# Transformer layers with modulated attention, routed experts, windowed attention and feed-forward

A Trainium2 kernel in Tile, and a series of changes to it. Each change is traced through the code, then its result is given.

`Ring` streams weight chunks from HBM into SBUF slots with `nc.sync.dma_start`; `take` hands a chunk to its consumer, and `done` gives the slot back so that `pump` loads the next chunk at once. Large products are split into high and low parts and summed on the tensor engine by the three matmuls of `mm3`, with the vector and scalar engines splitting, normalising and emptying PSUM. The two halves of `x` first hold the sums of the later `ada` chunks, which `ada_sum` reduces into `mod`; then `x` is reloaded from `A["x"]` and becomes the residual. The routed experts gather tokens by one-hot products and add their outputs into `x`, with an overflow loop for experts above `SLOTS` tokens, and a second layer with windowed attention and a feed-forward follows. Semaphores generated from the recorded reads and writes of each buffer order the engines and the DMAs.

## The inputs

The reference program's inputs, by name, type and shape:

~~~text
x: float32 [1, 256, 1024]
c: float32 [1, 1024]
ctx: float32 [1, 256, 1024]
c_ctx: float32 [1024]
w_ada: float32 [1, 1024, 6144]
b_ada: float32 [1, 6144]
attn_norm_w: float32 [1, 1024]
w_in: float32 [1, 1024, 1984]
q_norm_w: float32 [1, 256]
kv_norm_w: float32 [1, 128]
w_uq: float32 [1, 256, 768]
w_ukv: float32 [1, 128, 1024]
lambda_q1: float32 [1, 64]
lambda_k1: float32 [1, 64]
lambda_q2: float32 [1, 64]
lambda_k2: float32 [1, 64]
subln_w: float32 [1, 128]
w_out: float32 [1, 1024, 1024]
ffn_norm_w: float32 [1, 1024]
router_w: float32 [1, 1024, 32]
router_b: float32 [1, 32]
w1: float32 [1, 32, 1024, 2048]
b1: float32 [1, 32, 2048]
w2: float32 [1, 32, 1024, 1024]
b2: float32 [1, 32, 1024]
final_norm_w: float32 [1024]
p_2: float32 [1, 1, 256, 256]
w_in_2: float32 [1, 1024, 1280]
w_pool_2: float32 [1, 4, 128, 128]
pool_scale_2: float32 [1, 512]
attn_sinks_2: float32 [1, 8]
w_out_2: float32 [1, 1024, 1024]
ln1_g_2: float32 [1, 1024]
ln1_b_2: float32 [1, 1024]
w_ff1_2: float32 [1, 1024, 4096]
w_ff2_2: float32 [1, 4096, 1024]
ln2_g_2: float32 [1, 1024]
ln2_b_2: float32 [1, 1024]
w_ple_2: float32 [1, 256, 1024]
w_ple_gate_2: float32 [1, 1024, 1024]
b_ple_gate_2: float32 [1, 1024]
~~~

## The kernel

This version passes the check below. Parts that the changes do not touch are left out, as marked.

~~~python
import math
from collections import deque
from contextlib import ExitStack
import numpy as np
import concourse.bass as bass
import concourse.tile as tile
from concourse import mybir
F32 = mybir.dt.float32
F32R = mybir.dt.float32r
BF16 = mybir.dt.bfloat16
I32 = mybir.dt.int32
U32 = mybir.dt.uint32
AF = mybir.ActivationFunctionType
OP = mybir.AluOpType
AX = mybir.AxisListType
PSUM = bass.MemoryType.PSUM
D = 1024
KT = 8
NE = 32
SLOTS = 64
EB = 2
WB = 7
TAIL = 5
NL = 5
R1, R2, R3, R4 = 5, 0, 4, 6
EPS = 1e-6
LN_EPS = 1e-5
ALPHA = 2.0 ** 0.25
DIFF_SCALE = 64 ** -0.5
MLA_SCALE = 192 ** -0.5
LAM_INIT = 0.8 - 0.6 * math.exp(-0.0)
SLOPES = [2.0 ** (-(h + 1)) for h in range(8)]
LAST = ("win2", "wout2", "ff1", "ff2", "gate")
WIN = ("cq", "dq0", "dq1", "dk0", "dk1", "dv0", "dv1")
EARLY = ("cq", "kr", "dk0")
PROJ = ("dv0", "u", "dq0", "dk1", "dq1", "dv1")
REST = {"u": 4, "dq0": 4, "dk1": 4, "dq1": 4}
C_ID, C_TRI, C_IOTA, C_COS, C_SIN, C_ALIBI, C_IO32, C_SEL, C_N = 0, 128, 256, 384, 512, 640, 896, 928, 960
def shape_constants():
    kc = np.zeros((128, C_N), np.float32)
    p = np.arange(128)
    kc[:, C_ID:C_ID + 128] = np.eye(128)
    kc[:, C_TRI:C_TRI + 128] = (p[:, None] < p[None, :])
    kc[:, C_IOTA:C_IOTA + 128] = (p % SLOTS)[None, :]
    n = 256
    row = np.repeat(np.arange(n // 64, dtype=np.float32), 64)
    col = np.tile(np.arange(64, dtype=np.float32), n // 64)
    inv = np.float32(10000.0) ** (-np.arange(16, dtype=np.float32) / np.float32(16))
    ang = np.stack([row[:, None] * inv, col[:, None] * inv], axis=1).astype(np.float32)
    cos, sin = np.cos(ang), np.sin(ang)
    c64 = np.stack([cos, cos], axis=2).reshape(n, 64)
    s64 = np.stack([-sin, sin], axis=2).reshape(n, 64)
    for t in range(2):
        kc[:, C_COS + 64 * t:C_COS + 64 * t + 64] = c64[128 * t:128 * t + 128]
        kc[:, C_SIN + 64 * t:C_SIN + 64 * t + 64] = s64[128 * t:128 * t + 128]
    dist = p[:, None] + 128 - np.arange(256)[None, :]
    kc[:, C_ALIBI:C_ALIBI + 256] = np.where((dist >= 0) & (dist < 128), -dist, -1e30)
    kc[:, C_IO32:C_IO32 + 32] = np.arange(32)[None, :]
    kc[:, C_SEL:C_SEL + 32] = (p[:, None] % 32 == np.arange(32)[None, :])
    pool = np.zeros((128, 4, 384), np.float32)
    for g, w in enumerate((2, 4, 8, 16)):
        a = np.zeros((256, 256), np.float64)
        for t in range(256):
            lo = max(t + 1 - w, 0)
            a[t, lo:t + 1] = 1.0 / (t + 1 - lo)
            a[t, t] -= 1.0
        at = a.T
        pool[:, g, :256] = at[:128]
        pool[:, g, 256:] = at[128:, 128:]
    return kc, pool.reshape(128, 1536)
V = {}
_n = 0
# ... lines 73 to 76 left out
V_N = _n
SHAPES = {
    "x": (256, D), "ctx": (256, D), "colv": (128, V_N), "kc": (128, C_N), "pool": (128, 1536),
    "ada": (D, 6 * D), "win": (7, 128, 2048), "wkr": (128, 1536), "wuq": (128, 1536), "wukv": (128, 1024),
    "wout": (D, D), "w1": (NE, D, 2 * D), "b1": (NE, 2 * D), "w2": (NE, D, D), "b2": (NE, D),
    "rows": (6, D), "win2": (5, 128, 2048), "wpool": (128, 512), "wout2": (D, D), "ff1": (16, 128, 2048),
    "ff2": (4 * D, D), "wple": (256, D), "pT": (128, 512), "wgate": (4, 128, 2048),
}
class Ring:
    def __init__(self, nc, chunks):
        self.nc, self.chunks = nc, chunks
        self.free, self.live = deque(), deque()
        self.nxt = 0
        self.made = 0
        self.short = set()
        self.last = next(i for i, c in enumerate(chunks) if c[0] in LAST) - TAIL
    def add(self, pool, n, short=False):
        if short:
            self.short.add(pool)
        for _ in range(n):
            self.free.append((pool, f"w{self.made}"))
            self.made += 1
        self.pump()
    def pump(self):
        while self.free and self.nxt < len(self.chunks):
            name, src, shape = self.chunks[self.nxt]
            slot = next((s for s in self.free if self.nxt < self.last or s[0] not in self.short), None)
            if slot is None:
                return
            self.free.remove(slot)
            pool, tag = slot
            t = pool.tile([128, 2048], F32, name=tag)
            n = int(np.prod(shape))
            dst = t[:src.shape[0], :n] if len(shape) == 1 else t[:, :n]
            if len(shape) == 2:
                dst = dst.rearrange("p (a b) -> p a b", a=shape[0])
            elif len(shape) == 3:
                dst = dst.rearrange("p (a b c) -> p a b c", a=shape[0], b=shape[1])
            if len(shape) == 3:
                for a in range(shape[0]):
                    self.nc.sync.dma_start(dst[:, a], src[:, a])
            else:
                self.nc.sync.dma_start(dst, src)
            self.live.append((name, dst, (pool, tag)))
            self.nxt += 1
    def has(self, name):
        return any(c[0] == name for c in self.live)
    def take(self, name):
        i = next(i for i, c in enumerate(self.live) if c[0] == name)
        _, t, slot = self.live[i]
        del self.live[i]
        def done():
            self.free.append(slot)
            self.pump()
        return t, done
def w1_view(w, p, c):
    return w[256 * c:256 * c + 256].rearrange("(k p) (g f) -> p k g f", p=128, g=2)[:, :, :, 512 * p:512 * p + 512]
def rows2(w, c):
    return w[256 * c:256 * c + 256].rearrange("(k p) d -> p k d", p=128)
def build(tc, A, out, stop=None):
    nc = tc.nc
    opened = []
    def pool(name, side="left", space=None, bufs=1):
        st = ExitStack()
        kw = dict(name=name, bufs=bufs, reuse_waits="tile")
        if space is not None:
            kw["space"] = space
        else:
            kw["side"] = side
        p = st.enter_context(tc.tile_pool(**kw))
        opened.append(st)
        def close():
            opened.remove(st)
            st.close()
        return p, close
    def finish():
        while opened:
            opened.pop().close()
    pe, act, dve, gps = nc.tensor, nc.scalar, nc.vector, nc.gpsimd
    chunks = []
    def add(name, src, *shape):
        chunks.append((name, src, shape))
    ada = A["ada"]
    later_ada = deque((q, c) for q in (2, 3, 4, 5) for c in range(4))
# ... lines 161 to 200 left out
    def mm3(o, l, r, start, stop):
        pe.matmul(o, l[1], r[0], start=start, stop=False, skip_group_check=True)
        pe.matmul(o, l[0], r[1], start=False, stop=False, skip_group_check=True)
        pe.matmul(o, l[0], r[0], start=False, stop=stop, skip_group_check=True)
    def mm(o, l, r, start=True, stop=True):
        pe.matmul(o, l, r, start=start, stop=stop, skip_group_check=True)
    def parts(hi, lo, src, eng=dve):
        a = act.copy(hi, src)
        return a, eng.tensor_tensor(lo, src, hi, op=OP.subtract)
    cpool, _ = pool("persist")
    x = cpool.tile([128, 2, D], F32, name="x")
    kc = cpool.tile([128, C_N], F32, name="kc")
    cv = cpool.tile([128, V_N], F32, name="cv")
    junk = cpool.tile([128, D], BF16, name="junk")
    mod = cpool.tile([128, 4, KT], F32, name="mod")
    mh = cpool.tile([128, 8], F32, name="mh")
    ones = cpool.tile([128, 128], F32, name="ones")
    sel = cpool.tile([128, 32], BF16, name="sel")
    gps.memset(mh, -0.5)
    gps.memset(ones, 1.0)
    warm = cpool.tile([128, 1], F32, name="warm")
    gps.tensor_tensor(warm, ones[:, 0:1], mh[:, 0:1], op=OP.pow)
    def vec(name):
        a, b = V[name]
        return cv[:, a:b]
    ident = kc[:, C_ID:C_ID + 128]
    state = {}
    def rstd_of(pl, ss, n, eps, name):
        w = ss.shape[1]
        v = pl.tile([128, w], F32, name=name + "v", bufs=2)
        dve.tensor_scalar(v, ss, 1.0 / n, eps, op0=OP.mult, op1=OP.add)
        r = pl.tile([128, w], F32, name=name + "r", bufs=2)
        state["pow"] = gps.tensor_tensor(r, v, mh[:, :w], op=OP.pow).ins
        return r
    r1pool, _ = pool("ring1")
    xm, _ = pool("xm")
    hpool, h_close = pool("hT")
    wk, wk_close = pool("work", "right")
    psB, psB_close = pool("psB", space=PSUM)
    psA, psA_close = pool("psA", space=PSUM)
    wl, wl_close = pool("whl")
    xtp, xtp_close = pool("xt", "right")
    xt = {t: xtp.tile([128, D], F32, name="xt", bufs=4) for t in range(4)}
    aw = {}
    def load_ada(j):
        for c in range(2):
            aw[j, c] = xtp.tile([128, 4, 2, 256], F32, name="aw", bufs=4)
            v = ada[512 * c:512 * c + 512, 0:2 * D].rearrange("(k p) (g n) -> p k g n", p=128, g=2)
            for g in range(2):
                nc.sync.dma_start(aw[j, c][:, :, g], v[:, :, g, 256 * j:256 * j + 256])
    nc.sync.dma_start(cv, A["colv"])
    for t in range(2):
        nc.sync.dma_start(xt[2 + t], A["x"][128 * t:128 * t + 128])
    nc.sync.dma_start(kc, A["kc"])
    load_ada(0)
    ring.add(r1pool, 1)
    for t in range(2):
        nc.sync.dma_start(xt[t], A["ctx"][128 * t:128 * t + 128])
    ring.add(r1pool, 1)
    load_ada(1)
    ring.add(r1pool, 1)
    load_ada(2)
    load_ada(3)
    ring.add(r1pool, R1 - 3)
    b1p = cpool.tile([96, 2 * D], BF16, name="b1p")
    def b1_parts():
        w, done = ring.take("b1")
        for h in range(4):
            cols, f = slice(512 * h, 512 * h + 512), w[:, 512 * h:512 * h + 512]
            act.copy(b1p[0:32, cols], f)
            dve.tensor_tensor(f, f, b1p[0:32, cols], op=OP.subtract)
            m = wk.tile([32, 512], BF16, name="b1m")
            act.copy(m, f)
            dve.tensor_tensor(f, f, m, op=OP.subtract)
            act.copy(b1p[32:64, cols], m)
            act.copy(b1p[64:96, cols], f)
        done()
    cs = hpool.tile([128, KT, 32], F32, name="cs")
    gps.memset(cs, 0.0)
    c2 = cv[:, V["c"][0]:V["cc"][1]]
    ce = hpool.tile([128, 16], F32, name="ce")
    act.activation(ce, c2, AF.Exp, scale=-1.0)
    dve.tensor_scalar(ce, ce, 1.0, None, op0=OP.add)
    dve.reciprocal(ce, ce)
    dve.tensor_tensor(cs[:, :, 0:2].rearrange("p k j -> p j k"), ce.rearrange("p (j k) -> p j k", j=2),
                      c2.rearrange("p (j k) -> p j k", j=2), op=OP.mult)
    m0 = hpool.tile([128, 2, KT, 2], F32, name="m0")
    am = hpool.tile([128, KT, 2], F32, name="am")
    def ada_group(j):
        ps = psB.tile([128, 512], F32, name="tp")
        for c in range(2):
            for g in range(4):
                mm(ps[32 * g:32 * g + 32, :], cs[:, 4 * c + g, :], aw[j, c][:, g].rearrange("p a n -> p (a n)"),
                   c == 0, c == 1)
        sb = wk.tile([128, 512], F32, name="pT", bufs=2)
        act.copy(sb, ps)
        o = psA.tile([128, 512], F32, name="tpA")[:, 0:8]
        for b in range(4):
            mm(o[:, 2 * b:2 * b + 2], sb[:, 128 * b:128 * b + 128], kc[:, C_SEL:C_SEL + 2])
        ks = slice(2 * j, 2 * j + 2)
        ba = vec("bada")[:, 0:16].rearrange("p (h k) -> p h k", h=2)[:, :, ks, None].to_broadcast([128, 2, 2, 2])
        dve.tensor_tensor(m0[:, :, ks], o.rearrange("p (h k j) -> p h k j", h=2, k=2), ba, op=OP.add)
        dve.scalar_tensor_tensor(am[:, ks], m0[:, 1, ks], 1.0, vec("anw")[:, ks, None].to_broadcast([128, 2, 2]),
                                 op0=OP.add, op1=OP.mult)
    acc_ada = {}
    later_ada = deque((q, c) for q in (2, 3, 4, 5) for c in range(4))
    def ada_rest():
        w, done = ring.take("ada")
        q, c = later_ada.popleft()
        if c == 0:
            if q >= 4:
                ada_sum(q - 2)
            acc_ada[q] = x[:, q % 2]
        a = acc_ada[q]
        for j in range(2):
            sc = cs[:, 2 * c + j, 0:1]
            if c == 0 and j == 0:
                act.activation(a, w[:, j], AF.Identity, scale=sc)
            else:
                dve.scalar_tensor_tensor(a, w[:, j], sc, a, op0=OP.mult, op1=OP.add)
        done()
    def ada_sum(q):
        a = acc_ada.pop(q)
        o = psB.tile([128, 512], F32, name="tp")[:, 0:KT]
        for b in range(KT):
            mm(o[:, b:b + 1], a[:, 128 * b:128 * b + 128], ones[:, 0:1])
        dve.tensor_tensor(mod[:, q - 2], o, vec("bada")[:, KT * q:KT * q + KT], op=OP.add)
    xhT = [xm.tile([128, KT, 256], F32, name="xm", bufs=2) for _ in range(2)]
    def norm_x(t):
        ss = hpool.tile([128, 1], F32, name="ss", bufs=2)
        act.activation(junk, xt[t], AF.Square, accum_out=ss)
        r = rstd_of(hpool, ss, D, EPS, "nx")
        return dve.tensor_scalar(xt[t], xt[t], r, None, op0=OP.mult)
    def tr_x(s):
        norm_x(2 * s)
        last = norm_x(2 * s + 1)
        for k in range(0, KT, 2):
            tp = psB.tile([128, 512], F32, name="sc", bufs=2)
            for j in range(2):
                for t in range(2):
                    tr = pe.transpose(tp[:, 256 * j + 128 * t:256 * j + 128 * t + 128],
                                 xt[2 * s + t][:, 128 * (k + j):128 * (k + j) + 128], ident)
            (act.copy if k % 4 else dve.tensor_copy)(
                xhT[s][:, k:k + 2], tp.rearrange("p (j t) -> p j t", j=2))
        return last.ins, tr.ins
    hTh = hpool.tile([128, KT, 512], F32R, name="hTh")
    hTl = hpool.tile([128, KT, 512], F32R, name="hTl")
    def h_make(s, ks):
        cols = slice(256 * s, 256 * s + 256)
        for k in ks:
            v = xhT[s][:, k]
            dve.tensor_scalar(v, v, am[:, k, 1 - s:2 - s], m0[:, 0, k, 1 - s:2 - s], op0=OP.mult, op1=OP.add)
            act.copy(hTh[:, k, cols], v)
        for k in ks:
            dve.tensor_tensor(hTl[:, k, cols], xhT[s][:, k], hTh[:, k, cols], op=OP.subtract)
    def split_to(pl, src, bufs=3, eng=dve):
        n = src.shape[-1] * (src.shape[1] if len(src.shape) == 3 else 1)
        h = pl.tile([128, 1024], F32R, name="wh", bufs=bufs)[:, :n]
        l = pl.tile([128, 1024], F32R, name="wlo", bufs=bufs)[:, :n]
        if len(src.shape) == 3:
            h = h.rearrange("p (k n) -> p k n", k=src.shape[1])
            l = l.rearrange("p (k n) -> p k n", k=src.shape[1])
        parts(h, l, src, eng)
        return h, l
    def do_rope(dst, src, n):
        tmp = ptp.tile([128, 2, 256], F32, name="rtmp", bufs=1)[:, :, :n]
        def table(c, t):
            return kc[:, c + 64 * t:c + 64 * t + 64][:, None, :].to_broadcast([128, n // 64, 64])
        for t in range(2):
            dve.tensor_tensor(tmp[:, t].rearrange("p (n h k) -> p (n h) k", h=4, k=16).rearrange("p (m h) k -> p m h k", h=2),
                              src[:, t].rearrange("p (m h k) -> p m h k", h=2, k=16)[:, :, ::-1, :],
                              table(C_SIN, t).rearrange("p n (h k) -> p n h k", k=16), op=OP.mult)
            dve.tensor_tensor(dst[:, t].rearrange("p (n k) -> p n k", k=64), src[:, t].rearrange("p (n k) -> p n k", k=64),
                              table(C_COS, t), op=OP.mult)
        dve.tensor_tensor(dst, dst, tmp, op=OP.add)
    deferred = deque()
    ready = set()
    K = {}
    def proj(name, banks=None):
# ... lines 380 to 382 left out
        def split(half):
            if half == 0:
                res["w"] = ring.take(name)
            w, done = res["w"]
            r = split_to(wl, w[:, 4 * half:4 * half + 4, :])
            if half == 1:
                done()
            return r
        def mms(ks, w):
            if 0 in ks:
                res["o"] = [(banks or (lambda: psA.tile([128, 2, 256], F32, name="pj", bufs=2)))()
# ... lines 394 to 400 left out
        def post():
            o = res["o"]
            if name == "cq":
                ss = ptp.tile([128, 2], F32, name="sq")
# ... lines 405 to 407 left out
                q = ptp.tile([128, 2, 256], F32, name="pa", bufs=1)
                for t in range(2):
                    dve.tensor_scalar(q[:, t], o[0][:, t], r[:, t:t + 1], None, op0=OP.mult)
                def later():
                    tp = psA.tile([128, 2, 256], F32, name="tpA")
# ... lines 413 to 415 left out
                    f = ptp.tile([128, 2, 256], F32, name="rtmp", bufs=1)
                    for c in range(2):
                        dve.tensor_scalar(f[:, c], tp[:, c], vec("qnw")[:, c:c + 1], None, op0=OP.mult)
                    h, l = [wk.tile([128, 2, 256], F32R, name=n, bufs=EB) for n in ("e0", "e1")]
# ... lines 420 to 422 left out
            elif name == "kr":
                ss = ptp.tile([128, 4], F32, name="sk")
# ... lines 425 to 428 left out
                c = ptp.tile([128, 4, 128], F32, name="pa", bufs=1)
                for t in range(4):
                    dve.tensor_scalar(c[:, t], o[t // 2][:, t % 2, :128], r[:, t:t + 1], None, op0=OP.mult)
                kr = ptp.tile([128, 4, 2, 64], F32, name="pc", bufs=1)
# ... lines 433 to 435 left out
                def later():
                    tp = psA.tile([128, 512], F32, name="tpA")
                    for t in range(4):
                        pe.transpose(tp[:, 128 * t:128 * t + 128], c[:, t], ident)
                    f = ptp.tile([128, 512], F32, name="rtmp", bufs=1)
                    dve.tensor_scalar(f, tp, vec("kvw"), None, op0=OP.mult)
                    h, l = [wk.tile([128, 512], F32R, name=n, bufs=EB) for n in ("e0", "e1")]
                    parts(h, l, f)
                    state["ck"] = h, l
                    tp = psB.tile([128, 512], F32, name="tp")
                    for t in range(4):
                        pe.transpose(tp[:, 128 * t:128 * t + 128], kr[:, t].rearrange("p a b -> p (a b)"), ident)
                    state["krT"] = qk.tile([128, 512], F32, name="krT")
                    act.copy(state["krT"], tp)
                deferred.append(later)
            elif name[:2] == "dq":
                i = int(name[2])
                q = ptp.tile([128, 2, 256], F32, name="pd", bufs=1)
                do_rope(q, o[0], 256)
                def later():
                    tp = psA.tile([128, 2, 256], F32, name="tpA")
# ... lines 457 to 459 left out
                    hi = qk.tile([128, 2, 2, 256], F32R, name="Q", bufs=2)
                    lo = qk.tile([128, 2, 256], F32R, name="qlo", bufs=2)
# ... lines 462 to 469 left out
            elif name[:2] == "dk":
                i = int(name[2])
                kb = [ptp.tile([128, 2, 256], F32, name=n, bufs=1) for n in ("pa", "pc")]
                act.copy(kb[0], o[0])
                do_rope(kb[1], o[1], 256)
                def later():
                    K["k", i] = kk = qk.tile([128, 2, 2, 512], F32R, name="K", bufs=2)
                    for h in range(2):
                        tp = psA.tile([128, 512], F32, name="tpA")
# ... lines 479 to 493 left out
    def unit_proj(name):
        split, mms, post = proj(name)
        return [(lambda h=h: split(h), lambda w, h=h: mms(range(4 * h, 4 * h + 4), w), post if h else None)
                for h in range(2)]
    def unit_uq():
        def mm_nope(w):
            o = [psA.tile([128, 2, 256], F32, name="pj", bufs=2) for _ in range(2)]
            h, l = state["cq"]
            for i in range(4):
                for c in range(2):
                    mm3(o[i // 2][:, i % 2], (w[0][:, c, 128 * i:128 * i + 128], w[1][:, c, 128 * i:128 * i + 128]),
                        (h[:, c], l[:, c]), c == 0, c == 1)
            state["uqo"] = o
        def post_nope():
            for b in range(2):
                (act.copy if b else dve.tensor_copy)(qnT[:, 2 * b:2 * b + 2, :], state["uqo"][b])
        def mm_rope(w):
            o = psB.tile([128, 2, 256], F32, name="sc", bufs=2)
            h, l = state["cq"]
            for t in range(2):
                for c in range(2):
                    mm3(o[:, t], (h[:, c, 128 * t:128 * t + 128], l[:, c, 128 * t:128 * t + 128]),
                        (w[0][:, c], w[1][:, c]), c == 0, c == 1)
            state["uqr"] = o
        def post_rope():
            q = ptp.tile([128, 2, 256], F32, name="pd", bufs=1)
            do_rope(q, state["uqr"], 256)
            def later():
                tp = psA.tile([128, 2, 256], F32, name="tpA")
                for h in range(2):
                    for t in range(2):
                        pe.transpose(tp[:, h, 128 * t:128 * t + 128], q[:, t, 128 * h:128 * h + 128], ident)
                act.copy(qrT, tp)
            deferred.append(later)
        def split_nope():
            state["uq"] = ring.take("uq")
            return split_to(wl, state["uq"][0][:, :1024].rearrange("p (c n) -> p c n", c=2))
        def split_rope():
            r = split_to(wl, state["uq"][0][:, 1024:].rearrange("p (c n) -> p c n", c=2))
            state["uq"][1]()
            return r
        return [(split_nope, mm_nope, post_nope), (split_rope, mm_rope, post_rope)]
    def unit_ukv():
        def split():
            w, done = ring.take("ukv")
            r = split_to(wl, w)
            done()
            return r
        def mms(w):
            h, l = state["ck"]
            for i in range(8):
                p = (psA if i % 2 else psB).tile([128, 512], F32, name="pj" if i % 2 else "sc", bufs=2)
# ... lines 546 to 556 left out
    lam = wk.tile([128, 4], F32, name="lam")
    lv = vec("lam")
    dve.tensor_tensor(lam[:, 0:2], lv[:, 0:4:2], lv[:, 1:4:2], op=OP.mult)
    lp = psB.tile([128, 512], F32, name="tp")
    mm(lp[:, 0:2], ones, lam[:, 0:2])
    act.activation(lam[:, 2:4], lp[:, 0:2], AF.Exp)
    nlam = wk.tile([128, 1], F32, name="nlam")
    dve.tensor_tensor(nlam, lam[:, 3:4], lam[:, 2:3], op=OP.subtract)
    dve.tensor_scalar(nlam, nlam, -LAM_INIT, None, op0=OP.add)
    subs = wk.tile([128, 1], F32, name="subs")
# ... lines 567 to 569 left out
    S = {}
    groups = {}
    def step_ready(s):
        kind, i, _ = steps[s]
        if kind == "m":
            return "ukv" in ready
        return {f"dk{i // 2}", f"dq{i // 2}", f"dv{i // 2}"} <= ready
    def scores(s):
        kind, i, t = steps[s]
        ts = slice(128 * t, 128 * t + 128)
        b = [psB.tile([128, 512], F32, name="sc", bufs=2) for _ in range(2)]
# ... lines 581 to 592 left out
    def soft(s):
# ... lines 594 to 596 left out
        nb = wk.tile([128, 2], F32, name="nb", bufs=2)
        ss = wk.tile([128, 2], F32, name="ssd", bufs=3)
        es = []
        for c in range(2):
            dve.tensor_reduce(nb[:, c:c + 1], b[c], axis=AX.X, op=OP.max)
            dve.tensor_scalar(nb[:, c:c + 1], nb[:, c:c + 1], -scale, None, op0=OP.mult)
            e = wk.tile([128, 512], F32, name=f"e{c}", bufs=EB)
# ... lines 604 to 612 left out
    def trans(s):
        S[s]["pT"] = []
        for c, e in enumerate(S[s]["es"]):
            tp = psB.tile([128, 512], F32, name="tp")
            for k in range(4):
                pe.transpose(tp[:, 128 * k:128 * k + 128], e[:, 128 * k:128 * k + 128], ident)
            pT = wk.tile([128, 512], F32, name="pT", bufs=2)
            (dve.tensor_copy if c else act.copy)(pT, tp)
            S[s]["pT"].append(pT)
    def attend(s):
        kind, i, t = steps[s]
        g = (kind, i if kind == "m" else i // 2)
        if g not in groups:
            groups[g] = dict(o=psB.tile([128, 4, 128], F32, name="o"), n=0)
        G = groups[g]
# ... lines 628 to 639 left out
        G["mix"] = mix = wk.tile([128, 4, 128], F32, name="mix", bufs=2)
# ... lines 641 to 645 left out
        sq = wk.tile([128, 4], F32, name="sqd", bufs=2)
# ... lines 647 to 652 left out
    def mix_t(g):
        while len(mixT) < 2:
            mixT.append(xm.tile([128, KT, 256], F32R, name="xm", bufs=2))
        tp = psB.tile([128, 512], F32, name="tp")
# ... lines 657 to 659 left out
        if g[0] == "d":
            src = wk.tile([128, 512], F32, name="pT", bufs=2)
# ... lines 662 to 666 left out
    def side_steps():
        while side["next"] < len(steps) and step_ready(side["next"]):
            n = side["next"]
            scores(n)
            soft(n)
            trans(n)
            attend(n)
            side["next"] += 1
# ... lines 675 to 688 left out
    E = {"cq": proj("cq", lambda: psB.tile([128, 2, 256], F32, name="o")), "kr": proj("kr"),
         "dk0": proj("dk0", lambda: psB.tile([128, 2, 256], F32, name="sc", bufs=2))}
    W = {}
# ... lines 692 to 720 left out
    for name in EARLY:
        E[name][2]()
        while deferred:
            deferred.popleft()()
    dve.tensor_copy(sel, kc[:, C_SEL:C_SEL + 32])
    qnT = qk.tile([128, 4, 256], F32, name="Q", bufs=2)
    qrT = qk.tile([128, 2, 256], F32, name="qrT")
    knT = qk.tile([128, 4, 512], F32, name="K", bufs=2)
    krT = state["krT"]
    vM = qk.tile([128, 4, 512], F32, name="vM")
    vD = qk.tile([128, 4, 512], F32, name="vD")
# ... lines 732 to 740 left out
    r2pool, _ = pool("ring2")
    ring.add(r2pool, R2)
    r3pool, r3_close = pool("ring3")
    ring.add(r3pool, R3, True)
    mxp, mx_close = pool("wout", "right")
    gaB = mxp.tile([128, D], F32, name="gaB")
    seq = [(c, j) for c in (2, 3, 0, 1) for j in range(2)]
    acc = [[psC.tile([128, 512], F32, name="acc", bufs=4) for _ in range(2)] for _ in range(2)]
    def out_units(name, mixT, acc, pl):
        live = {}
        def split(c, j):
            if j == 0:
                live[c] = ring.take(name)
            r = split_to(pl, live[c][0][:, j])
            if j == 1:
                live[c][1]()
            return r
        def mms(i, c, j, w, ts=(0, 1)):
            k = 2 * c + j
            for t in ts:
                for b in range(2):
                    mm3(acc[t][b], [m[:, k, 128 * t:128 * t + 128] for m in mixT],
                        [v[:, 512 * b:512 * b + 512] for v in w], i == 0, i == 7)
        return [(lambda c=c, j=j: split(c, j), lambda w, ts=(0, 1), i=i, c=c, j=j: mms(i, c, j, w, ts))
                for i, (c, j) in enumerate(seq)]
    us = out_units("wout", mixT, acc, mxp)
    ws = {}
    for i, (_, m) in enumerate(us):
        for j in range(i, min(i + 3, len(us))):
            if j not in ws:
                ws[j] = us[j][0]()
        if i < 6:
            m(ws[i])
        if i == 5:
            b1_parts()
            for q in (4, 5):
                ada_sum(q)
            for t in range(2):
                nc.sync.dma_start(x[:, t], A["x"][128 * t:128 * t + 128])
        if i == 0:
            for b in range(2):
                tp = psB.tile([128, 512], F32, name="tp")
                for j in range(4):
                    mm(tp[:, 128 * j:128 * j + 128], mod[:, 0, 4 * b + j:4 * b + j + 1].to_broadcast([128, 128]), ident)
                act.copy(gaB[:, 512 * b:512 * b + 512], tp)
    for t in range(2):
        for i in (6, 7):
            us[i][1](ws[i], (t,))
    for t in range(2):
        for b in range(2):
            cols = slice(512 * b, 512 * b + 512)
            y = wk.tile([128, 512], F32, name=f"e{b}", bufs=EB)
            dve.tensor_tensor(y, acc[t][b], gaB[:, cols], op=OP.mult)
# ... lines 794 to 804 left out
    ple = plp.tile([128, 2, D], F32, name="ple")
    rowA = plp.tile([128, D], F32, name="rowA")
    nc.scalar.dma_start(rowA, A["rows"][0:1].to_broadcast([128, D]))
    mo, mo_close = pool("moe", "right")
    r4pool, r4_close = pool("ring4")
    ring.add(r4pool, R4, True)
    mw, mw_close = pool("moework", "right")
    rp, rp_close = pool("route", "right")
    psM, psM_close = pool("psM", space=PSUM)
    xh2 = xm.tile([128, 2, D], F32, name="xm", bufs=2)
    a2 = mo.tile([128, KT], F32, name="a2")
# ... lines 816 to 818 left out
    gfB = mo.tile([128, 512], F32, name="gfB")
    gp = psM.tile([128, 512], F32, name="hid", bufs=2)
    for h in range(2):
        for b in range(4):
            mm(gp[64 * h:64 * h + 64, 128 * b:128 * b + 128],
               gf[:, 4 * h + b:4 * h + b + 1].to_broadcast([128, 64]), ident)
    act.copy(gfB, gp)
    trib = rp.tile([128, 128], BF16, name="trib")
    onesb = rp.tile([128, 128], BF16, name="onesb")
    gps.tensor_copy(trib, kc[:, C_TRI:C_TRI + 128])
    gps.memset(onesb, 1.0)
    for t in range(2):
        ss = rp.tile([128, 1], F32, name="ss2", bufs=2)
# ... lines 832 to 834 left out
    def modulated(dst, src, k, eng):
        if eng == 0:
            dve.tensor_scalar(dst, src, a2[:, k:k + 1], sf[:, k:k + 1], op0=OP.mult, op1=OP.add)
        else:
            act.activation(dst, src, AF.Identity, bias=sf[:, k:k + 1], scale=a2[:, k:k + 1])
    hfT = xm.tile([128, KT, 256], F32, name="xm", bufs=2)
    for t in range(2):
        for k4 in range(2):
            tp = psM.tile([128, 4, 128], F32, name="tp", bufs=3)
# ... lines 844 to 848 left out
    lgp = psM.tile([128, 2, 32], F32, name="y")
# ... lines 850 to 853 left out
    lg = rp.tile([128, 2, 32], F32, name="lgs")
    dve.tensor_tensor(lg, lgp, vec("rb")[:, None, :].to_broadcast([128, 2, 32]), op=OP.add)
    top8 = rp.tile([128, 2, 8], F32, name="top8")
    ix = rp.tile([128, 2, 8], U32, name="ix")
# ... lines 858 to 860 left out
    ixf = rp.tile([128, 2, 4], F32, name="ixf")
    dve.tensor_copy(ixf, ix[:, :, 0:4])
    ex = rp.tile([128, 2, 4], F32, name="ex")
    dve.tensor_tensor(ex, top8[:, :, 0:4], top8[:, :, 0:1].to_broadcast([128, 2, 4]), op=OP.subtract)
    act.activation(ex, ex, AF.Exp)
    sm = rp.tile([128, 2], F32, name="sm")
# ... lines 867 to 870 left out
    oh4 = rp.tile([128, 2, 4, 32], F32, name="oh4")
    g4 = rp.tile([128, 2, 4, 32], F32, name="g4")
    mask = rp.tile([128, 2, 32], BF16, name="mask")
    gates = mo.tile([128, 2, 32], F32, name="gates")
# ... lines 875 to 879 left out
    rkp = psM.tile([128, 3, 32], F32, name="y")
# ... lines 881 to 883 left out
    rankm = mo.tile([128, 2, 32], F32, name="rankm")
# ... lines 885 to 887 left out
    def one_hot(q):
        oh = mo.tile([128, 2, 2, SLOTS], F32, name="oh", bufs=2)
        for t in range(2):
            dve.tensor_tensor(oh[:, t], iota2, rankm[:, t, 2 * q:2 * q + 2][:, :, None]
                              .to_broadcast([128, 2, SLOTS]), op=OP.is_equal)
        return oh
    def gather(oh, xg):
        n = xg.shape[2]
        for k4 in range(2):
            g = psM.tile([128, 4, 128], F32, name="tp", bufs=3)
# ... lines 898 to 903 left out
    def gather_pair(q):
        xg[q] = mo.tile([128, KT, 128], F32, name="xg", bufs=2)
        gather(one_hot(q).rearrange("p t e s -> p t (e s)"), xg[q])
    xg = {}
    gather_pair(0)
    pT = rp.tile([128, 2, 256], F32, name="pT")
    nc.scalar.dma_start(pT, A["pT"].rearrange("p (k t) -> p k t", k=2))
    w, done = ring.take("ple")
    for t in range(2):
        for h in range(2):
            o = psM.tile([128, 512], F32, name="cb", bufs=2)
# ... lines 915 to 923 left out
    cnt = mo.tile([1, 33], I32, name="cnt")
    dve.tensor_copy(cnt[:, 0:32], rkp[0:1, 2])
    cmx = rp.tile([1, 1], F32, name="cmx")
    dve.tensor_reduce(cmx, rkp[0:1, 2], axis=AX.X, op=OP.max)
    dve.tensor_copy(cnt[:, 32:33], cmx)
    def gemm1(xgs, w, p, selector):
        hid = psM.tile([128, 512], F32, name="hid", bufs=2)
# ... lines 931 to 942 left out
    def swiglu(hid):
        g = mw.tile([128, 256], F32, name="g", bufs=2)
        u = mw.tile([128, 256], F32, name="u", bufs=2)
        s = mw.tile([128, 256], F32, name="s", bufs=2)
# ... lines 947 to 952 left out
    def gemm2(a, w, y, p):
        tp = psM.tile([128, 2, 128], F32, name="tp", bufs=3)
        for j in range(2):
            pe.transpose(tp[:, j], a[:, 128 * j:128 * j + 128], ident)
        aT = mw.tile([128, 2, 128], F32, name="aT", bufs=2)
# ... lines 958 to 964 left out
    def gated_t(rank, gate, base):
        tp = psM.tile([128, 256], F32, name="tp", bufs=3)
        og = mw.tile([128, 2, 128], F32, name="og", bufs=2)
        for t in range(2):
            src = kc[:, C_IOTA:C_IOTA + 128]
            if base:
                b = mw.tile([128, 128], F32, name="iob", bufs=1)
# ... lines 972 to 975 left out
        gT = mw.tile([128, 256], F32, name="gT", bufs=2)
        act.copy(gT, tp)
        return gT
    def combine(y, gT, end):
        ys = mw.tile([128, 512], F32, name="ys", bufs=2)
        dve.tensor_tensor(ys, y, gfB, op=OP.mult)
        return lambda: end(ys, gT)
    def combine2(ys, gT):
        for t in range(2):
            cb = [psM.tile([128, 512], F32, name="cb", bufs=2) for _ in range(2)]
            for d in range(2):
                mm(cb[d], gT[64 * d:64 * d + 64, 128 * t:128 * t + 128], ys[64 * d:64 * d + 64])
            for d in range(2):
                cols = slice(512 * d, 512 * d + 512)
                dve.tensor_tensor(x[:, t, cols], x[:, t, cols], cb[d], op=OP.add)
    def overflow():
        most = nc.values_load(cnt[0:1, 32:33], min_val=0, max_val=256)
        ovw, ovg = [mo.tile([128, KT, 128], F32, name="xg", bufs=2) for _ in range(2)]
        ovw = ovw.rearrange("p k n -> p (k n)")
        with tc.If(most > SLOTS):
            ov, ov_close = pool("over", "right")
            with tc.For_i(0, NE) as e:
                cs1 = ov.tile([1, 1], I32, name="cs1")
                dve.tensor_copy(cs1, cnt[0:1, bass.ds(e, 1)])
                have = nc.values_load(cs1[0:1, 0:1], min_val=0, max_val=256)
                with tc.If(have > SLOTS):
                    rk = ov.tile([128, 2, 1], F32, name="rk")
                    gt = ov.tile([128, 2, 1], F32, name="gt")
                    sl = ov.tile([96, 1], BF16, name="sl")
# ... lines 1005 to 1009 left out
                    def w1c(p):
                        def get(k):
                            w = ovw.rearrange("p (g n) -> p g n", g=2)
                            v = w1e[128 * k:128 * k + 128].rearrange("p (g f) -> p g f", g=2)
                            nc.sync.dma_start(w, v[:, :, 512 * p:512 * p + 512])
                            return w, lambda: None
                        return get
                    def w2c(p):
                        def get(k):
                            nc.sync.dma_start(ovw, w2e[128 * (4 * p + k):128 * (4 * p + k) + 128])
                            return ovw, lambda: None
                        return get
                    for j in range(1, 4):
                        io = ov.tile([128, SLOTS], F32, name="io")
                        dve.tensor_scalar(io, kc[:, C_IOTA:C_IOTA + SLOTS], float(SLOTS * j), None, op0=OP.add)
                        o = ov.tile([128, 2, SLOTS], F32, name="o")
# ... lines 1026 to 1029 left out
                        y = psM.tile([128, 512], F32, name="y")
# ... lines 1031 to 1036 left out
    def b2_term():
        b2x = rp.tile([128, 512], F32, name="b2x")
        for h in range(2):
            nc.scalar.dma_start(b2x[64 * h:64 * h + 32], A["b2"][:, 512 * h:512 * h + 512])
        gd = rp.tile([128, 2, 128], F32, name="gd")
# ... lines 1042 to 1044 left out
        gdT = rp.tile([128, 256], F32, name="gdT")
        gp = psM.tile([128, 512], F32, name="cb", bufs=2)
# ... lines 1047 to 1052 left out
        for t in range(2):
            for h in range(2):
                rows, cols = slice(64 * h, 64 * h + 32), slice(512 * h, 512 * h + 512)
                gp = psM.tile([128, 512], F32, name="cb", bufs=2)
                mm(gp, gdT[rows, 128 * t:128 * t + 128], b2x[rows])
                dve.tensor_tensor(x[:, t, cols], x[:, t, cols], gp, op=OP.add)
    def ring_w(name):
        cur = {}
        def get(k):
            if k % 2 == 0:
                cur["w"] = ring.take(name)
            w, done = cur["w"]
            return w[:, k % 2], done if k % 2 else lambda: None
        return get
    acts, ys = {}, {}
    def experts(e0, e1, before_last=None):
        if e0 // 2 not in xg:
            gather_pair(e0 // 2)
        for e in range(e0, e1 + 1):
# ... lines 1072 to 1081 left out
            if e < e1:
# ... lines 1083 to 1085 left out
                ys[e] = psM.tile([128, 512], F32, name="y")
# ... lines 1087 to 1105 left out
    class Stream:
        def __init__(self, splits):
            self.splits, self.out = splits, deque()
        def ahead(self, n=WB, eng=dve):
            while self.splits and len(self.out) < n:
                self.out.append(self.splits.popleft()(eng))
        def next(self, more=True):
            if more:
                self.ahead()
            return self.out.popleft()
# ... lines 1116 to 1125 left out
    def first_splits():
# ... lines 1127 to 1130 left out
        cb = [[psM.tile([128, 512], F32, name=n, bufs=2) for _ in range(2)] for n in ("hid", "cb")]
# ... lines 1132 to 1135 left out
    def to_t(t, bank):
        if not xT:
            xT.extend(xm.tile([128, KT, 256], F32R, name="xm", bufs=2) for _ in range(2))
        for k4 in range(2):
            tp = bank(k4)
            for k in range(4):
                pe.transpose(tp[:, k], x[:, t, 128 * (4 * k4 + k):128 * (4 * k4 + k) + 128], ident)
            a, b = parts(*[m[:, 4 * k4:4 * k4 + 4, 128 * t:128 * t + 128] for m in xT], tp)
        return a.ins, b.ins
    norm3, norm3_end, xT = [], [], []
    def last_combine(cb, ys, gT):
# ... lines 1147 to 1149 left out
        for t in range(2):
# ... lines 1151 to 1153 left out
            norm3_end[:] = to_t(t, lambda k: psM.tile([128, 4, 128], F32, name="tp", bufs=3))
        for t in range(2):
            ss = plp.tile([128, 2], F32, name="ss3", bufs=2)
            for h in range(2):
                act.activation(junk[:, :512], cb[t][h], AF.Square, scale=1 / 32, accum_out=ss[:, h:h + 1])
            r = plp.tile([128, 2], F32, name="ss4", bufs=2)
            dve.scalar_tensor_tensor(r[:, 0:1], ss[:, 0:1], EPS, ss[:, 1:2], op0=OP.add, op1=OP.add)
            gps.tensor_tensor(r[:, 1:2], r[:, 0:1], mh[:, :1], op=OP.pow)
            dg = plp.tile([128, 128], F32, name="dg", bufs=2)
# ... lines 1163 to 1173 left out
    def row(i, r):
        nc.scalar.dma_start(r, A["rows"][i:i + 1].to_broadcast([128, D]))
        return r
    rowB, rowC = [bk.tile([128, D], F32, name=n) for n in ("rowB", "rowC")]
    g1, b1 = row(1, rowB), row(2, rowC)
    poolA = bt.tile([128, 4, 384], F32, name="poolA")
    nc.scalar.dma_start(poolA, A["pool"].rearrange("p (g n) -> p g n", g=4))
    wpool = bt.tile([128, 4, 128], F32, name="wpool")
    nc.scalar.dma_start(wpool, A["wpool"].rearrange("p (g n) -> p g n", g=4))
    def bank():
        return psZ.tile([128, 2, 256], F32, name="acc", bufs=4)
    def weights_still(o):
        for half in range(2):
            w = ws.next()
            for c in range(2):
                for k in range(4):
                    kk = 4 * half + k
                    mm3(o[:, c], (w[0][:, k, 128 * c:128 * c + 128], w[1][:, k, 128 * c:128 * c + 128]),
                        (xT[0][:, kk], xT[1][:, kk]), kk == 0 and c == 0, kk == KT - 1)
        return o
# ... lines 1194 to 1202 left out
    def tokens_half(o, ws, t):
        for kk in range(KT):
            w = ws[kk // 4]
            mm3(o[:, t], (xT[0][:, kk, 128 * t:128 * t + 128], xT[1][:, kk, 128 * t:128 * t + 128]),
                (w[0][:, kk % 4], w[1][:, kk % 4]), kk == 0 and t == 0, kk == KT - 1)
    def bank_t(k4):
        return psZ.tile([128, 4, 128], F32, name=("tp", "o")[k4])
# ... lines 1210 to 1214 left out
    kT2 = bt.tile([128, 2, 256], F32, name="kT2")
    vS = bt.tile([128, 2, 128], F32, name="vS")
    q2T = bt.tile([128, 4, 256], F32, name="q2T")
    uS = bt.tile([128, 4, 256], F32, name="uS").rearrange("p (t a) n -> p t (a n)", t=2)
    mixT2 = [bt.tile([128, KT, 256], F32R, name=n) for n in ("mix2h", "mix2l")]
    tokens_half(*first, 1)
    kv = first[0]
    kS = bt.tile([128, 512], F32, name="eT", bufs=2)[:, 0:256].rearrange("p (t n) -> p t n", t=2)
# ... lines 1223 to 1225 left out
    tp = psZ.tile([128, 2, 128], F32, name="tp")
# ... lines 1227 to 1232 left out
    rB = bt.tile([128, 256], F32, name="rB")
    tp = psZ.tile([128, 256], F32, name="o")
# ... lines 1235 to 1243 left out
    def swa_scores(b):
        n = 256 if b else 128
        s2 = bt.tile([128, 8, n], F32, name=f"s2{b}")
        mx = bt.tile([128, 8], F32, name="mx", bufs=2)
        for h in range(8):
            half = slice(64 * (h % 2), 64 * (h % 2) + 64)
            p = psZ.tile([128, 256], F32, name="sc", bufs=2)[:, :n]
# ... lines 1251 to 1254 left out
        nm = bt.tile([128, 8], F32, name="nm", bufs=2)
        dve.tensor_scalar(nm, mx, -1.0, None, op0=OP.mult)
        es = bt.tile([128, 8], F32, name="es", bufs=2)
        dve.tensor_tensor(es, sink, mx, op=OP.subtract)
        act.activation(es, es, AF.Exp)
        sm = bt.tile([128, 8], F32, name="sm", bufs=2)
# ... lines 1261 to 1265 left out
    def swa_out(b):
        s2, sm = sk[b]
        nt = 2 if b else 1
        o = psZ.tile([128, 8, 64], F32, name="o")
        for h2 in range(4):
            tp = psZ.tile([128, 2, 2, 128], F32, name="tp")
# ... lines 1272 to 1274 left out
            eT = bt.tile([128, 512], F32, name="eT", bufs=2).rearrange("p (i j q) -> p i j q", i=2, j=2)
# ... lines 1276 to 1281 left out
        y = bt.tile([128, 8, 64], F32, name="y2")
        dve.tensor_tensor(y, o, sm[:, :, None].to_broadcast([128, 8, 64]), op=OP.mult)
        y = y.rearrange("p h e -> p (h e)")
        tp = psZ.tile([128, 4, 128], F32, name="tp")
# ... lines 1286 to 1288 left out
    def put_mix(src, k0, t0, nt):
        hi = mixT2[0][:, k0:k0 + src.shape[1], t0:t0 + nt]
        act.copy(hi, src)
        dve.tensor_tensor(mixT2[1][:, k0:k0 + src.shape[1], t0:t0 + nt], src, hi, op=OP.subtract)
# ... lines 1293 to 1301 left out
    dS = bt.tile([128, 4, 256], F32, name="q2T")
# ... lines 1303 to 1309 left out
    yp = bt.tile([128, 4, 256], F32, name="uS")
# ... lines 1311 to 1317 left out
    def acc4():
        return [[psZ.tile([128, 512], F32, name="acc", bufs=4) for _ in range(2)] for _ in range(2)]
    def to_acc(acc, a, k, w, t, b, start, stop):
        mm3(acc[t][b], [m[:, k, 128 * t:128 * t + 128] for m in a],
            [v[:, 0, 512 * b:512 * b + 512] for v in w], start, stop)
    def layer_norm(t, acc, g, b):
        st = bk.tile([128, 2, 6], F32, name="st", bufs=2)
# ... lines 1325 to 1328 left out
        mv = bk.tile([128, 2], F32, name="mv", bufs=2)
# ... lines 1330 to 1357 left out
    def ff1(c):
        o = psZ.tile([128, 2, 256], F32, name="sc", bufs=2)
        weights_still(o)
        r = bf.tile([128, 2, 256], F32, name="relu", bufs=2)
        act.activation(r, o, AF.Relu)
        dve.tensor_tensor(r, r, r, op=OP.mult)
        ff_parts(c, r)
    def ff_parts(c, r):
        hi = bf.tile([128, 2, 256], F32R, name="ffh", bufs=2)
        lo = bf.tile([128, 2, 256], F32R, name="ffl", bufs=2)
        parts(hi, lo, r)
        ffT[c] = hi, lo
    def ff2(c):
        a = ffT.pop(c)
        for j in range(2):
            w = ws.next()
            for t in range(2):
                for b in range(2):
                    to_acc(acc, a, j, w, t, b, c == 0 and j == 0, False)
    first = [(psZ.tile([128, 2, 256], F32, name="sc", bufs=2), [ws.next(False), ws.next(False)]) for _ in range(2)]
# ... lines 1378 to 1384 left out
    for c, (o, _) in enumerate(first):
        r = bf.tile([128, 2, 256], F32, name="relu", bufs=2)
        act.activation(r, o, AF.Relu)
        tp = psZ.tile([128, 2, 256], F32, name=("tp", "o")[c])
# ... lines 1389 to 1391 left out
        r = bf.tile([128, 2, 256], F32, name="relu", bufs=2)
# ... lines 1393 to 1414 left out
    def gate(o, c, ts):
        cols = slice(256 * c, 256 * c + 256)
        n = ts.stop - ts.start
        g = bf.tile([128, 2, 256], F32, name="relu", bufs=2)[:, :n]
# ... lines 1419 to 1421 left out
        y = bf.tile([128, 2, 256], F32, name="yo", bufs=2)[:, :n]
# ... lines 1423 to 1441 left out
    def cols(v):
        return np.asarray(v, np.float32).reshape(-1, 128).T
    kc, pool = shape_constants()
    cv = np.zeros((128, V_N), np.float32)
    def put(name, a):
        lo, hi = V[name]
        cv[:a.shape[0], lo:hi] = a
# ... lines 1449 to 1460 left out
    def ktiles(w):
        return w.reshape(-1, 128, w.shape[1]).transpose(1, 0, 2).reshape(128, -1)
# ... lines 1463 to 1483 left out
def kernel(**inputs):
# ... lines 1485 to 1489 left out
    for name, a in laid.items():
        assert a.shape == SHAPES[name], (name, a.shape)
        arrays[f"in_{name}_dram"] = np.ascontiguousarray(a)
        aps[name] = nc.dram_tensor(f"in_{name}_dram", a.shape, mybir.dt.from_np(a.dtype), kind="ExternalInput").ap()
    out = nc.dram_tensor("out_0_dram", (256, D), F32, kind="ExternalOutput").ap()
# ... lines 1495 to 1499 left out
~~~

## The check

Each version is built for the chip and then run in the instruction-level simulator with its race detector on. The run must end, and the outputs must be finite and agree with the reference within bounds. A version can fail by a data race (a PSUM bank conflict among them), a semaphore race, a deadlock, NaN or inf, wrong values, a read of memory that it has not written, or a refusal by the build. The simulator fills memory that was never written with NaN and refuses most reads of bytes that still belong to an earlier tile. Tile gives a tile its slot at its first write; tiles of one tag take their slots in the order in which the code first writes them, while other ready work may be reordered; a deadlock over slots is found when the kernel is built.

## Change 1, to the kernel above

~~~diff
--- before.py
+++ after.py
@@ -89,6 +89,7 @@
         self.nxt = 0
         self.made = 0
         self.short = set()
+        self.lent = next(i for i, c in enumerate(chunks) if c[0] == "wout") + 2
         self.last = next(i for i, c in enumerate(chunks) if c[0] in LAST) - TAIL
     def add(self, pool, n, short=False):
         if short:
@@ -97,6 +98,13 @@
             self.free.append((pool, f"w{self.made}"))
             self.made += 1
         self.pump()
+    def lend(self, t):
+        self.free.append((None, t))
+        self.pump()
+    def limit(self, pool):
+        if pool is None:
+            return self.lent
+        return self.last if pool in self.short else len(self.chunks)
     def pump(self):
         while self.free and self.nxt < len(self.chunks):
             name, src, shape = self.chunks[self.nxt]
@@ -308,22 +316,21 @@
         w, done = ring.take("ada")
         q, c = later_ada.popleft()
         if c == 0:
-            if q >= 4:
-                ada_sum(q - 2)
-            acc_ada[q] = x[:, q % 2]
-        a = acc_ada[q]
+            acc_ada[q] = psA.tile([128, 512], F32, name="ad")
         for j in range(2):
-            sc = cs[:, 2 * c + j, 0:1]
-            if c == 0 and j == 0:
-                act.activation(a, w[:, j], AF.Identity, scale=sc)
-            else:
-                dve.scalar_tensor_tensor(a, w[:, j], sc, a, op0=OP.mult, op1=OP.add)
+            for h in range(2):
+                g = 2 * h + j
+                mm(acc_ada[q][32 * g:32 * g + 32, :], cs[:, 2 * c + j, :], w[:, j, 512 * h:512 * h + 512], c == 0, c == 3)
         done()
+        if c == 3:
+            ada_sum(q)
     def ada_sum(q):
-        a = acc_ada.pop(q)
-        o = psB.tile([128, 512], F32, name="tp")[:, 0:KT]
+        sb = wk.tile([128, 512], F32, name="pT", bufs=2)
+        act.copy(sb, acc_ada.pop(q))
+        o = psA.tile([128, 512], F32, name="tpA")[:, 0:KT]
         for b in range(KT):
-            mm(o[:, b:b + 1], a[:, 128 * b:128 * b + 128], ones[:, 0:1])
+            r = slice(64 * (b // 4), 64 * (b // 4) + 64)
+            mm(o[:, b:b + 1], sb[r, 128 * (b % 4):128 * (b % 4) + 128], kc[r, C_SEL:C_SEL + 1])
         dve.tensor_tensor(mod[:, q - 2], o, vec("bada")[:, KT * q:KT * q + KT], op=OP.add)
     xhT = [xm.tile([128, KT, 256], F32, name="xm", bufs=2) for _ in range(2)]
     def norm_x(t):
@@ -773,8 +780,6 @@
             m(ws[i])
         if i == 5:
             b1_parts()
-            for q in (4, 5):
-                ada_sum(q)
             for t in range(2):
                 nc.sync.dma_start(x[:, t], A["x"][128 * t:128 * t + 128])
         if i == 0:
~~~

The change accumulates the later `ada` chunks by matmul in a PSUM tile `ad` instead of in `x`, sums them in `ada_sum` from 64-row slices, and adds the uncalled `lend` and `limit`. Two things are to be checked: whether the `ada_sum` matmuls from the two row halves may write one `tpA` bank as issued, and whether each `start` flag in `ad` clears only its own group's quadrant.

`ada_sum` issues eight matmuls into one `tpA` tile, each writing one column, `o[:, b:b + 1]`, over 128 partitions. The slice `r` is rows 0 to 63 for b = 0 to 3 and rows 64 to 127 for b = 4 to 7, and it cuts both `sb` and `kc`. The operands thus start at partitions 0 and 64, two different row tiles of the array, while every output covers partitions 0 to 127 of the same bank. The calls stand back to back on one engine, with no wait between b = 3 and b = 4. The Trainium skill's page "PSUM — Partial Sum Buffer" says that different row tiles may not write one bank at the same time and that software must order them. The write of column 4 therefore races the write of column 3.

In `ad`, `g = 2 * h + j` gives each matmul its own 32 partitions, and `cs[:, 2 * c + j, :]` is 32 columns wide. A start at c == 0 clears the bank only in the quadrant written, so the four groups stay apart. This place holds; the race in `tpA` remains.

Verdict: it fails with a data race.

Result: the version failed with a data race.

~~~text
PsumBankConflict: PSUM bank conflict (core 0): PE WRITE(tpA_1174) and the earlier PE WRITE(tpA_1174) both use PSUM bank 4, partitions 0-31, and nothing orders them: the earlier instruction is PE instruction #637 and engine PE is only synchronized with PE instructions through #629. PSUM collision: two Tensor Engine matmuls from different row tiles (stationary operands at SBUF partitions 0 and 64, tiling mode 64x128) write the same PSUM bank quadrant (partitions 0-127 and 0-127) without ordering. The PE array runs different row tiles of one tiling mode concurrently; on trn2 this is NRT error 1004 (PSUM_COLLISION) at 4 or more fp32 columns per matmul and silently wrong sums at 1-2 columns. Order the two with a semaphore wait, or put them on different banks. (neuron-cc's scheduler fences such pairs, in a pass concourse does not run; Tile serializes the accesses to each PSUM bank.)
[cut]
~~~

## Change 2, to the kernel above

This one passes the check and is taken as given; some later changes start from it.

~~~diff
--- before.py
+++ after.py
@@ -35,7 +35,7 @@
 EARLY = ("cq", "kr", "dk0")
 PROJ = ("dv0", "u", "dq0", "dk1", "dq1", "dv1")
 REST = {"u": 4, "dq0": 4, "dk1": 4, "dq1": 4}
-C_ID, C_TRI, C_IOTA, C_COS, C_SIN, C_ALIBI, C_IO32, C_SEL, C_N = 0, 128, 256, 384, 512, 640, 896, 928, 960
+C_ID, C_TRI, C_IOTA, C_COS, C_SIN, C_ALIBI, C_IO32, C_SEL, C_HALF, C_N = 0, 128, 256, 384, 512, 640, 896, 928, 960, 962
 def shape_constants():
     kc = np.zeros((128, C_N), np.float32)
     p = np.arange(128)
@@ -57,6 +57,7 @@
     kc[:, C_ALIBI:C_ALIBI + 256] = np.where((dist >= 0) & (dist < 128), -dist, -1e30)
     kc[:, C_IO32:C_IO32 + 32] = np.arange(32)[None, :]
     kc[:, C_SEL:C_SEL + 32] = (p[:, None] % 32 == np.arange(32)[None, :])
+    kc[:, C_HALF:C_HALF + 2] = (p[:, None] % 32 == 0) & (p[:, None] // 64 == np.arange(2)[None, :])
     pool = np.zeros((128, 4, 384), np.float32)
     for g, w in enumerate((2, 4, 8, 16)):
         a = np.zeros((256, 256), np.float64)
@@ -89,6 +90,7 @@
         self.nxt = 0
         self.made = 0
         self.short = set()
+        self.lent = next(i for i, c in enumerate(chunks) if c[0] == "wout") + 2
         self.last = next(i for i, c in enumerate(chunks) if c[0] in LAST) - TAIL
     def add(self, pool, n, short=False):
         if short:
@@ -97,15 +99,22 @@
             self.free.append((pool, f"w{self.made}"))
             self.made += 1
         self.pump()
+    def lend(self, t):
+        self.free.append((None, t))
+        self.pump()
+    def limit(self, pool):
+        if pool is None:
+            return self.lent
+        return self.last if pool in self.short else len(self.chunks)
     def pump(self):
         while self.free and self.nxt < len(self.chunks):
             name, src, shape = self.chunks[self.nxt]
-            slot = next((s for s in self.free if self.nxt < self.last or s[0] not in self.short), None)
+            slot = next((s for s in self.free if self.nxt < self.limit(s[0])), None)
             if slot is None:
                 return
             self.free.remove(slot)
             pool, tag = slot
-            t = pool.tile([128, 2048], F32, name=tag)
+            t = tag if pool is None else pool.tile([128, 2048], F32, name=tag)
             n = int(np.prod(shape))
             dst = t[:src.shape[0], :n] if len(shape) == 1 else t[:, :n]
             if len(shape) == 2:
@@ -262,6 +271,7 @@
     load_ada(2)
     load_ada(3)
     ring.add(r1pool, R1 - 3)
+    ring.lend(x.rearrange("p t d -> p (t d)"))
     b1p = cpool.tile([96, 2 * D], BF16, name="b1p")
     def b1_parts():
         w, done = ring.take("b1")
@@ -308,22 +318,20 @@
         w, done = ring.take("ada")
         q, c = later_ada.popleft()
         if c == 0:
-            if q >= 4:
-                ada_sum(q - 2)
-            acc_ada[q] = x[:, q % 2]
-        a = acc_ada[q]
+            acc_ada[q] = psA.tile([128, 512], F32, name="ad")
         for j in range(2):
-            sc = cs[:, 2 * c + j, 0:1]
-            if c == 0 and j == 0:
-                act.activation(a, w[:, j], AF.Identity, scale=sc)
-            else:
-                dve.scalar_tensor_tensor(a, w[:, j], sc, a, op0=OP.mult, op1=OP.add)
+            for h in range(2):
+                g = 2 * h + j
+                mm(acc_ada[q][32 * g:32 * g + 32, :], cs[:, 2 * c + j, :], w[:, j, 512 * h:512 * h + 512], c == 0, c == 3)
         done()
+        if c == 3:
+            ada_sum(q)
     def ada_sum(q):
-        a = acc_ada.pop(q)
-        o = psB.tile([128, 512], F32, name="tp")[:, 0:KT]
+        sb = wk.tile([128, 512], F32, name="pT", bufs=2)
+        act.copy(sb, acc_ada.pop(q))
+        o = psA.tile([128, 512], F32, name="tpA")[:, 0:KT]
         for b in range(KT):
-            mm(o[:, b:b + 1], a[:, 128 * b:128 * b + 128], ones[:, 0:1])
+            mm(o[:, b:b + 1], sb[:, 128 * (b % 4):128 * (b % 4) + 128], kc[:, C_HALF + b // 4:C_HALF + b // 4 + 1])
         dve.tensor_tensor(mod[:, q - 2], o, vec("bada")[:, KT * q:KT * q + KT], op=OP.add)
     xhT = [xm.tile([128, KT, 256], F32, name="xm", bufs=2) for _ in range(2)]
     def norm_x(t):
@@ -773,8 +781,6 @@
             m(ws[i])
         if i == 5:
             b1_parts()
-            for q in (4, 5):
-                ada_sum(q)
             for t in range(2):
                 nc.sync.dma_start(x[:, t], A["x"][128 * t:128 * t + 128])
         if i == 0:
~~~

## Change 3, on top of change 2

~~~diff
--- before.py
+++ after.py
@@ -271,7 +271,6 @@
     load_ada(2)
     load_ada(3)
     ring.add(r1pool, R1 - 3)
-    ring.lend(x.rearrange("p t d -> p (t d)"))
     b1p = cpool.tile([96, 2 * D], BF16, name="b1p")
     def b1_parts():
         w, done = ring.take("b1")
~~~

The change removes the `ring.lend` call, so `x` no longer serves as a ring slot and stays unused until its reload from `A["x"]`. Two things are to be checked: whether the remaining slots make every chunk live before its `ring.take`, and whether the order in which chunks reuse those slots leaves no load and its consumers waiting on each other.

`r1pool` gives the ring five slots: three calls `ring.add(r1pool, 1)` and one `ring.add(r1pool, R1 - 3)`. Without `lend`, no entry of `free` has pool `None`, so `limit` returns `self.last` or `len(self.chunks)`. The `while` line keeps `nxt` below `len(self.chunks)`, hence a slot passes exactly when `nxt` is below `last` or its pool is not in `short`, which is the test printed in the kernel above. `ada_rest` still makes one `take` and one `done()` per call. The ring goes through the same `free` and `live` states as that kernel, so each `take` finds its chunk.

A refilled slot is a new tile of the same tag, loaded by a DMA that `done()` issues after the old chunk's readers, such as the four matmuls of `ada_rest` or the last `split_to`. A load therefore waits only for earlier code, and those readers need loads issued earlier still. In `ad`, the c == 0 matmuls of the next q wait for the `act.copy` of an `ada_sum` already called at c == 3. Every wait points backwards, and no circle closes.

Verdict: it passes the check.

Result: the version passed the check.

## Change 4, to the kernel above

~~~diff
--- before.py
+++ after.py
@@ -35,7 +35,7 @@
 EARLY = ("cq", "kr", "dk0")
 PROJ = ("dv0", "u", "dq0", "dk1", "dq1", "dv1")
 REST = {"u": 4, "dq0": 4, "dk1": 4, "dq1": 4}
-C_ID, C_TRI, C_IOTA, C_COS, C_SIN, C_ALIBI, C_IO32, C_SEL, C_N = 0, 128, 256, 384, 512, 640, 896, 928, 960
+C_ID, C_TRI, C_IOTA, C_COS, C_SIN, C_ALIBI, C_IO32, C_SEL, C_HALF, C_N = 0, 128, 256, 384, 512, 640, 896, 928, 960, 962
 def shape_constants():
     kc = np.zeros((128, C_N), np.float32)
     p = np.arange(128)
@@ -57,6 +57,7 @@
     kc[:, C_ALIBI:C_ALIBI + 256] = np.where((dist >= 0) & (dist < 128), -dist, -1e30)
     kc[:, C_IO32:C_IO32 + 32] = np.arange(32)[None, :]
     kc[:, C_SEL:C_SEL + 32] = (p[:, None] % 32 == np.arange(32)[None, :])
+    kc[:, C_HALF:C_HALF + 2] = (p[:, None] % 32 == 0) & (p[:, None] // 64 == np.arange(2)[None, :])
     pool = np.zeros((128, 4, 384), np.float32)
     for g, w in enumerate((2, 4, 8, 16)):
         a = np.zeros((256, 256), np.float64)
@@ -89,6 +90,7 @@
         self.nxt = 0
         self.made = 0
         self.short = set()
+        self.lent = next(i for i, c in enumerate(chunks) if c[0] == "wout") + 2
         self.last = next(i for i, c in enumerate(chunks) if c[0] in LAST) - TAIL
     def add(self, pool, n, short=False):
         if short:
@@ -97,15 +99,22 @@
             self.free.append((pool, f"w{self.made}"))
             self.made += 1
         self.pump()
+    def lend(self, t):
+        self.free.append((None, t))
+        self.pump()
+    def limit(self, pool):
+        if pool is None:
+            return self.lent
+        return self.last if pool in self.short else len(self.chunks)
     def pump(self):
         while self.free and self.nxt < len(self.chunks):
             name, src, shape = self.chunks[self.nxt]
-            slot = next((s for s in self.free if self.nxt < self.last or s[0] not in self.short), None)
+            slot = next((s for s in self.free if self.nxt < self.limit(s[0])), None)
             if slot is None:
                 return
             self.free.remove(slot)
             pool, tag = slot
-            t = pool.tile([128, 2048], F32, name=tag)
+            t = tag if pool is None else pool.tile([128, 2048], F32, name=tag)
             n = int(np.prod(shape))
             dst = t[:src.shape[0], :n] if len(shape) == 1 else t[:, :n]
             if len(shape) == 2:
@@ -262,6 +271,7 @@
     load_ada(2)
     load_ada(3)
     ring.add(r1pool, R1 - 3)
+    ring.lend(x.rearrange("p t d -> p (t d)"))
     b1p = cpool.tile([96, 2 * D], BF16, name="b1p")
     def b1_parts():
         w, done = ring.take("b1")
@@ -773,8 +783,6 @@
             m(ws[i])
         if i == 5:
             b1_parts()
-            for q in (4, 5):
-                ada_sum(q)
             for t in range(2):
                 nc.sync.dma_start(x[:, t], A["x"][128 * t:128 * t + 128])
         if i == 0:
~~~

The change lends `x` to the ring as a weight slot up to `lent` and drops the `ada_sum` calls for 4 and 5, leaving `ada_rest` as it was. Two things are to be checked: whether the `acc_ada` sums and the ring's chunks never need `x` at the same time, and whether `mod[:, 2]` and `mod[:, 3]` are written before they are read.

`ring.lend` puts `x` into `free`, and `pump` loads a chunk into it at once. Each `done()` of that slot refills it while `self.nxt < self.lent`. `ada_rest` is unchanged: it sets `acc_ada[q] = x[:, q % 2]` and writes the sums there. Chunk loads and sums thus overwrite each other in `x`. All of these are recorded accesses of one buffer and are ordered in code order, so this fault spoils numbers without stopping the run.

`mod` has four rows, and the last line of `ada_sum`, into `mod[:, q - 2]`, writes them. `ada_rest` calls `ada_sum(q - 2)` only at c == 0 with q >= 4, that is for sums 2 and 3, which fill rows 0 and 1. The queue `later_ada` ends with q = 5, and the loop over 4 and 5 is deleted, so rows 2 and 3 are never written. These are the last two of the six `ada` slices, the scale and gate that the expert layer needs as `a2` and `gf`, which are filled in lines left out. Reading them is a read of unwritten `mod`. It is met first, because values are compared only after the run ends.

Verdict: it reads memory that it has not written, or goes out of bounds.

Result: the version read memory that it had not written, or went out of bounds.

~~~text
RuntimeError: Attempt to read data for sbuf tensor mod_62 (id: 10) accessed memory that's uninitialized
~~~

## Change 5, on top of change 2

~~~diff
--- before.py
+++ after.py
@@ -57,7 +57,6 @@
     kc[:, C_ALIBI:C_ALIBI + 256] = np.where((dist >= 0) & (dist < 128), -dist, -1e30)
     kc[:, C_IO32:C_IO32 + 32] = np.arange(32)[None, :]
     kc[:, C_SEL:C_SEL + 32] = (p[:, None] % 32 == np.arange(32)[None, :])
-    kc[:, C_HALF:C_HALF + 2] = (p[:, None] % 32 == 0) & (p[:, None] // 64 == np.arange(2)[None, :])
     pool = np.zeros((128, 4, 384), np.float32)
     for g, w in enumerate((2, 4, 8, 16)):
         a = np.zeros((256, 256), np.float64)
~~~

The change deletes the line of `shape_constants` that fills the two `C_HALF` columns of `kc`, while `ada_sum` continues to use them. Two things are to be checked: whether `kc[:, C_HALF:C_HALF + 2]` holds the selector values by which `ada_sum` adds the row groups of `sb`, and whether the `kc` array still matches `C_N` and its entry in `SHAPES`.

`kc = np.zeros((128, C_N), np.float32)` starts every column at zero, and the deleted line was the only one that filled columns 960 and 961. `ada_sum` uses `kc[:, C_HALF + b // 4:C_HALF + b // 4 + 1]` as the moving operand of all eight matmuls. Each output column is the sum over 128 rows of `sb` times that column, which is now zero throughout. The next line adds `vec("bada")`, so `mod[:, q - 2]` equals the bias alone for q = 2 to 5, and the product of `cs` with the 16 later `ada` chunks is lost. `mod[:, 0]` goes into `gaB`, which scales the attention output, so the residual is wrong from there on.

The width is unaffected. `C_N` is still 962, `SHAPES` gives `kc` as `(128, C_N)`, the tile has the same width, and the shape `assert` in `kernel` is met. One DMA writes the whole tile, the two zero columns included, so nothing unwritten is read and no NaN arises. The run ends normally, with finite outputs that lack the modulation.

Verdict: it gives wrong values.

Result: the version gave wrong values.

~~~text
output 0 (1, 256, 1024): relative error 1.099e+00 (under 2e-2 is asked for); farthest at (0, 165, 412): -1.9358724355697632 for 5.610191822052002
~~~
